# A change to a kernel

A Trainium2 kernel in raw Bass. Each change is traced through the code before it is run; then its result is given, and at the end why.

## The inputs

From the reference program:

~~~python
D_MODEL = 1024
BATCH = 1
SEQ = 512
DEPTH = 1
DEC_BATCH = 8
DEC_SEQ = 16
PAST_LEN = 1024
CHUNK = 64
GM_CHUNK = 128
GM_HEADS = 8
GM_HEAD_DIM = 128
GM_WIDTH = GM_HEADS * GM_HEAD_DIM
SSD_HEADS = 16
SSD_HEAD_DIM = 64
SSD_WIDTH = SSD_HEADS * SSD_HEAD_DIM
SSD_GROUPS = 2
SSD_STATE = 128
CONV_W = 4
CONV_DIM = SSD_WIDTH + 2 * SSD_GROUPS * SSD_STATE
D_MIX = GM_WIDTH + SSD_WIDTH
D_IN_PROJ = 2 * GM_WIDTH + SSD_WIDTH + CONV_DIM + SSD_HEADS
D_FF = 2816
N_MOD = 9
EPS = 1e-6
kernel_name = "hymba_gmlp_ssd_macaron_adaln_stream"
_drawn_inputs = setup_inputs
def setup_inputs(seed: int = 0) -> dict:
    key = jax.random.key(seed)
    ks = jax.random.split(key, 25)
    f32 = jnp.float32
    def nrm(k, shape, s):
        return jax.random.normal(k, shape, f32) * s
    dt0 = jnp.exp(jax.random.uniform(ks[17], (DEPTH, SSD_HEADS), f32, math.log(1e-3), math.log(1e-1)))
    return {
        "x_prompt": nrm(ks[0], (BATCH, SEQ, D_MODEL), 1.0),
        "x_sample": nrm(ks[1], (DEC_BATCH, DEC_SEQ, D_MODEL), 1.0),
        "state_ssm": nrm(ks[2], (DEPTH, DEC_BATCH, SSD_HEADS, SSD_HEAD_DIM, SSD_STATE), 0.1),
        "state_conv": nrm(ks[3], (DEPTH, DEC_BATCH, CONV_W - 1, CONV_DIM), 0.5),
        "c_prompt": nrm(ks[4], (BATCH, D_MODEL), 1.0),
        "c_sample": nrm(ks[5], (DEC_BATCH, D_MODEL), 1.0),
        "w_ada": nrm(ks[6], (DEPTH, D_MODEL, N_MOD * D_MODEL), 0.5 * D_MODEL ** -0.5),
        "b_ada": nrm(ks[7], (DEPTH, N_MOD * D_MODEL), 0.02),
        "norm_g": 1.0 + nrm(ks[8], (DEPTH, 3, D_MODEL), 0.02),
        "ffn_w1": nrm(ks[9], (DEPTH, 2, D_MODEL, 2 * D_FF), D_MODEL ** -0.5),
        "ffn_w2": nrm(ks[10], (DEPTH, 2, D_FF, D_MODEL), D_FF ** -0.5),
        "w_in": nrm(ks[11], (DEPTH, D_MODEL, D_IN_PROJ), D_MODEL ** -0.5),
        "gm_norm_g": 1.0 + nrm(ks[12], (DEPTH, GM_WIDTH), 0.02),
        "gm_ws": nrm(ks[13], (DEPTH, GM_HEADS, GM_CHUNK, GM_CHUNK), GM_CHUNK ** -0.5),
        "gm_b": 1.0 + nrm(ks[14], (DEPTH, GM_HEADS, GM_CHUNK), 0.02),
        "conv_w": nrm(ks[15], (DEPTH, CONV_W, CONV_DIM), CONV_W ** -0.5),
        "conv_b": nrm(ks[16], (DEPTH, CONV_DIM), 0.02),
        "dt_bias": dt0 + jnp.log(-jnp.expm1(-dt0)),
        "a_log": jnp.log(jax.random.uniform(ks[18], (DEPTH, SSD_HEADS), f32, 1.0, 16.0)),
        "d_skip": 1.0 + nrm(ks[19], (DEPTH, SSD_HEADS), 0.1),
        "ssd_norm_g": 1.0 + nrm(ks[20], (DEPTH, SSD_WIDTH), 0.02),
        "w_out": nrm(ks[21], (DEPTH, D_MIX, D_MODEL), D_MIX ** -0.5),
        "final_norm_g": 1.0 + nrm(ks[22], (D_MODEL,), 0.02),
        "w_ada_final": nrm(ks[23], (D_MODEL, 2 * D_MODEL), 0.5 * D_MODEL ** -0.5),
        "b_ada_final": nrm(ks[24], (2 * D_MODEL,), 0.02),
    }
def setup_inputs(seed=0):
    import zlib
    import numpy as np
    out = dict(_drawn_inputs(seed))
    spreads = {}
    factors = {'gm_norm_g': 8.398,
     'gm_b': 46.035,
     'd_skip': 5.295,
     'ssd_norm_g': 32.939,
     'final_norm_g': 2.875,
     'b_ada_final': 2.833}
    for name, (base, spread) in spreads.items():
        noise = np.random.default_rng([zlib.crc32(name.encode()), seed]).standard_normal(out[name].shape)
        drawn = base * np.exp(spread * noise) if base else spread * noise
        out[name] = __import__('jax').numpy.asarray(drawn.astype(out[name].dtype))
    for name, factor in factors.items():
        out[name] = (out[name] * factor).astype(out[name].dtype)
    return out
~~~

## The kernel

This version passes the check below. Parts that the changes do not touch are left out, as marked.

~~~python
from contextlib import ExitStack
import concourse.bass as bass
from concourse import mybir
F32 = mybir.dt.float32
F32R = mybir.dt.float32r
ACT = mybir.ActivationFunctionType
ALU = mybir.AluOpType
AX = mybir.AxisListType
P = 128
D_MODEL = 1024
SEQ = 512
DEC_BATCH = 8
DEC_SEQ = 16
TOK = SEQ + DEC_BATCH * DEC_SEQ
# ... lines 15 to 17 left out
ST = TT - 1
KD = D_MODEL // P
NSTR = 1 + DEC_BATCH
GRP = TOK // DEC_SEQ
D_FF = 2816
FF_TILES = D_FF // P
# ... lines 24 to 26 left out
KQ = KD // 2
WB = KQ * P
SLOTS = 7
HEADS = 16
# ... lines 31 to 47 left out
PAD_P = SEQ + CONV_W - 1
# ... lines 49 to 61 left out
ADA_COLS = 2 * P
ADA_FIRST = 2 * D_MODEL // ADA_COLS
FIRST_CHUNK = (0, 4, 2, 6, 1, 5, 3, 7)
FIRST_RAW = (2, 3, 4, 0, 1, 2, 3, 4)
FIRST_TILE = (0, 1, 4, 5, 2, 3, 6, 7)
FIRST_ROWS = {0: (0, 1), 1: (2, 3), 2: (4,), 3: (5,), 4: (6, 7)}
FIRST_COLS = {0: (0, 1), 1: (2, 3), 3: (4, 5), 4: (6, 7)}
ADA_MAIN = N_MOD * D_MODEL // ADA_COLS
ADA_ALL = (N_MOD + 2) * D_MODEL // ADA_COLS
DUOS = (ADA_ALL - ADA_FIRST) // 2
DUO_GAP = (12, 14)
def trunk_program(nc, x_prompt, x_sample, state_ssm, state_conv, c_prompt, c_sample, w_ada, b_ada, norm_g,
                  ffn_w1, ffn_w2, w_in, gm_norm_g, gm_ws, gm_b, conv_w, conv_b, dt_bias, a_log, d_skip,
# ... lines 75 to 81 left out
    def sem(name):
        return top.enter_context(nc.semaphore(name))
    xT = sb("xT", [P, KD * TOK])
# ... lines 85 to 87 left out
    raw = [sb("raw0", [P, 4 * WB], stack=wbuf)]
    slots = [sb(f"slot{i}", [P, 2 * WB], F32R, wbuf) for i in range(4)]
# ... lines 90 to 100 left out
    after = sb("after", [P, 2, P])
    after_r = sb("after_r", [P, 2, P], F32R)
    stream_of = sb("stream_of", [P, DEC_BATCH])
    rT = sb("rT", [P, TOK])
# ... lines 105 to 115 left out
    vecs = sb("vecs", [P, 3, HEADS])
# ... lines 117 to 123 left out
    plain = ExitStack()
    hidf = sb("hidf", [P, 2 * KQ * TOK], stack=plain)
    hnf = sb("hnf", [P, KQ * 3 * TOK], stack=plain)
    plain.close()
    hid_hi = sb("hid_hi", [P, KQ * TOK], F32R, reg)
    hid_lo = sb("hid_lo", [P, KQ * TOK], F32R, reg)
    tT = sb("tT", [P, KQ * 3 * TOK], F32R, reg)
    slots += [sb(f"slot{i}", [P, 2 * WB], F32R, reg) for i in range(4, SLOTS - 1)]
# ... lines 132 to 139 left out
    raw.append(sb("raw1", [P, 4 * WB], stack=reg))
    s1w = sb("s1w", [P, WB], stack=reg)
    s2w = sb("s2w", [P, WB], stack=reg)
    tst = sb("tst", [P, TOK], stack=reg)
    slots.append(sb(f"slot{SLOTS - 1}", [P, 2 * WB], F32R, reg))
# ... lines 145 to 196 left out
    sb("below_y", [P, 2 * KQ * TOK], stack=reg)
# ... lines 198 to 203 left out
    U_Z = U_X + CT
    U_V = U_Z + KD
    U_OG = U_V + 2 * KD
    U_OY = U_OG + KD
    U_END = U_OY + KD
    c_in, setup_in, tok_sq = sem("c_in"), sem("setup_in"), sem("tok_sq")
    vecs_in = sem("vecs_in")
    x_in = [sem(f"x_in{i}") for i in range(TT)]
    masks_done = sem("masks_done")
    pool_step, act_step, dve_step = sem("pool_step"), sem("act_step"), sem("dve_step")
    c_silu = sem("c_silu")
    c_tr, c_used, quads_done = sem("c_tr"), sem("c_used"), sem("quads_done")
    par_tr = sem("par_tr")
# ... lines 217 to 221 left out
        sem("ch_mm"), sem("ch_row"), sem("ch_tr"), sem("ch_sum"))
    mod_ready = sem("mod_ready")
    w_in_sb = [sem(f"w_in_sb{i}") for i in range(2)]
# ... lines 225 to 230 stand in the diff
    hnf_ready, t_sum, thi_ready, t_ready = sem("hnf_ready"), sem("t_sum"), sem("thi_ready"), sem("t_ready")
    acc_free = [sem(f"acc_free{i}") for i in range(2)]
# ... lines 233 to 279 left out
    def kxn(w, k, n):
        return w[:, 0:k * n].rearrange("p (k n) -> p k n", n=n)
# ... lines 282 to 312 left out
    h0Ts = [bcf[:, q * SSD_G:(q + 1) * SSD_G, 0:SEQ].rearrange("p a (b n) -> p a b n", n=P) for q in range(2)]
    dt_hl = [dt_zr, dt_er]
    silg, hidp = tmp[0], tmp[1]
    snaps = {"s0": sq[:, 0:HALF], "p7": sq[:, HALF:TOK], "s1": rT[:, 0:HALF], "s2": rT[:, HALF:TOK]}
# ... lines 317 to 321 left out
    def hn_f(f):
        kk, odd = f % KQ, f // KQ
        return hnf[:, kk * 3 * TOK + odd * TOK:kk * 3 * TOK + (odd + 1) * TOK]
# ... lines 325 to 327 left out
    def t1_f(kk):
        o = (kk // 2 * KQ + KQ - 1) * TOK + kk % 2 * HALF
        return hidf[:, o:o + HALF]
    def t1_two(q):
        return hidf[:, (q * KQ + KQ - 1) * TOK:(q * KQ + KQ) * TOK].rearrange("p (k x) -> p k x", k=2)
    def t34_f(kk):
        return (xadd, rT)[kk % 2]
# ... lines 335 to 343 left out
    b11, t1, b21, b22 = quarter(0, 0), quarter(0, 1), quarter(KQ, 0), quarter(KQ, 1)
    t2, t3, t4 = (t_block(j) for j in range(3))
    hout = [rT[:, 0:BANK], ssum[:, 0:BANK]]
# ... lines 347 to 349 left out
    w1 = ffn_w1[0].rearrange("a (k p) n -> a p k n", p=P)
# ... lines 351 to 360 left out
    PART_OF = [part for part, kh in enumerate(PARTS) for _ in range(kh)]
    BLK_PAIR, BLK_DOWN, JOB_PAIR, JOB_DOWN, JOB_END = [], [], [], [], []
    for part, kh in enumerate(PARTS):
# ... lines 364 to 369 left out
        JOB_END += [BLK_DOWN[-1] + KQ, BLK_DOWN[-1] + KD]
    NB, JOBS = JOB_END[-1], len(JOB_END)
    SLOT0, RAW0 = (2, 4), (0, 1)
    BLOCK = {}
    for p, b in enumerate(BLK_PAIR):
        for j in range(4 if p < PLAIN else SLOTS):
            BLOCK[b + j] = ("plain" if p < PLAIN else "wino", p, j)
    for part, b in enumerate(BLK_DOWN):
# ... lines 378 to 380 left out
    def job_of(b):
        kind, p, j = BLOCK[b]
        return JOB_PAIR[p] if kind != "down" else JOB_DOWN[p] + j // KQ
# ... lines 384 to 390 stand in the diff
                    n += 16 if q in JOB_DOWN or q - 1 in JOB_DOWN else 32
        return n
    def slot_of(fi, b, lo, cols):
        return slots[(b + SLOT0[fi]) % SLOTS][:, lo * WB:lo * WB + cols]
    def source_of(fi, b):
        kind, p, j = BLOCK[b]
        w = raw[raw_of(fi, job_of(b))]
        if kind == "down":
# ... lines 399 to 405 stand in the diff
        kind, p, j = BLOCK[b]
        if kind != "down":
            return slot_of(fi, b, lo, WB)
# ... lines 409 to 412 left out
    def third_beside(fi, part):
        return fi == 1 and PARTS[part] == KQ - 1
# ... lines 415 to 439 left out
        def done(self, ins):
            ins.then_inc(self.s, 1)
            self.n += 1
            v = self.n if self.i is None else self.i * self.per + (self.n - self.start * self.per)
            self.eng.wait_ge(self.s, v)
# ... lines 445 to 470 left out
    def _(sp):
        def first_col(col):
            return col if isinstance(col, int) else sp.snap(col)
        def load_unit(n, i, rows, col):
# ... lines 475 to 479 left out
            sp.dma_start(kxn(wraw[n % 2], k, P), rows[:, :, bass.ds(col, P)]).then_inc(w_in_sb[n % 2], 16)
        def load_duo(duo, js=range(2)):
            m = ADA_FIRST + 2 * duo
            src, c = (wada, m) if m < ADA_MAIN else (wadaf, m - ADA_MAIN)
            if duo == DUO_GAP[0] + 1:
                sp.wait_ge(blk_done, BLK_DOWN[-1])
            elif not lane_of(duo):
                wait(sp, d_mm, duo)
            for j in js:
                sp.dma_start(kxn(duo_raw(duo, j), KD, ADA_COLS),
                             src[:, :, (c + j) * ADA_COLS:(c + j + 1) * ADA_COLS]).then_inc(duo_in(duo, j)[0], 16)
        def load_job(fi, r):
            w = raw[raw_of(fi, r)]
            done = raw_in[raw_of(fi, r)]
            if r >= 2:
                sp.wait_ge(blk_lo, fi * NB + JOB_END[r - 2])
            if r in JOB_PAIR:
                p = JOB_PAIR.index(r)
                for d in range(2):
                    sp.dma_start(kxn(w[:, 2 * d * WB:2 * (d + 1) * WB], KD, P),
                                 w1[fi][:, :, d * D_FF + p * P:d * D_FF + (p + 1) * P]).then_inc(done, 16)
                return
# ... lines 502 to 507 stand in the diff
                if r in duos:
                    load_duo(duos[r])
        def load_two(n, src, col):
            def two(i):
                for d in range(2):
                    load_unit(n + d, i, src, i * (2 * P) + (col + d * P))
            return two
        def load_first(s):
            m, r = FIRST_CHUNK[s], FIRST_RAW[s]
            if r < 2:
                sp.wait_ge(xt_tr, 2 * r + 2)
                sp.wait_ge(tok_sq, 2 * r + 2)
            elif s >= 3:
                sp.wait_ge(ch_mm, FIRST_RAW.index(r) + 1)
            sp.dma_start(kxn(ada_raw[r], KD, ADA_COLS),
                         wada[:, :, m * ADA_COLS:(m + 1) * ADA_COLS]).then_inc(ada_in[r], 16)
        sp.dma_start(c_row[0:1, :], c_prompt).then_inc(c_in, 16)
        sp.dma_start(c_row[1:NSTR, :], c_sample).then_inc(c_in, 16)
        for c in range(TT):
            src = x_prompt[0, c * P:(c + 1) * P, :] if c < ST else x_sample.rearrange("b t d -> (b t) d")
# ... lines 528 to 541 stand in the diff
        load_unit(U_X, 0, win, COL_X)
        load_unit(U_X + 1, 0, win, COL_X + P)
        sp.wait_ge(blk_lo, NB)
# ... lines 545 to 571 left out
        sp.dma_start(gm_g[:, :], gm_norm_g[0].partition_broadcast(P)).then_inc(mix_in, 16)
        sp.dma_start(gm_bias[:, :], gm_b[0].rearrange("h t -> (h t)").partition_broadcast(P)).then_inc(mix_in, 16)
# ... lines 574 to 578 left out
        for i in range(KD // 2):
            load_two(U_OY, wout[:, KD:2 * KD, :], 0)(i)
            if i == 0:
                sp.wait_ge(unit_done, U_OY)
                load_job(1, 0)
# ... lines 584 to 588 left out
        load_job(1, 1)
        load_ffn(1, 2, {2: DUO_GAP[1] + 2, JOB_PAIR[5] + 2: DUO_GAP[1] + 3})
        y_s = y_sample.rearrange("b t d -> (b t) d")
        for n, (h, c) in enumerate(HALF_ROWS):
# ... lines 593 to 598 left out
    def _(pool):
        st = Steps(pool, pool_step)
        def select(t, pattern, mult, base):
            st.done(nc.gpsimd.affine_select(out=t, in_=t, pattern=pattern, compare_op=ALU.is_ge, fill=0.0,
                                            base=base, channel_multiplier=mult))
        st.done(nc.gpsimd.memset(ident[:, :], 0.0))
        st.done(nc.gpsimd.affine_select(out=ident[:, :], in_=ident[:, :], pattern=[[-1, P]],
# ... lines 606 to 611 left out
        st.done(nc.gpsimd.memset(stream_of[:, :], 1.0))
# ... lines 613 to 615 left out
            v = t[:, 1, :].rearrange("p (b t) -> p b t", t=DEC_SEQ)
            select(v, [[-DEC_SEQ, DEC_BATCH], [0, DEC_SEQ]], 1, 0)
            select(v, [[DEC_SEQ, DEC_BATCH], [0, DEC_SEQ]], -1, DEC_SEQ - 1)
# ... lines 619 to 624 stand in the diff
                nc.gpsimd.memset(ssum[:, :], 0.0).then_inc(ssum_zero, 1)
# ... lines 626 to 634 stand in the diff
                f = FIRST_TILE[j] if m == 0 else j if used0 else j // 2 + KQ * (j % 2)
                t = tms[f % 2][:, :] if used0 else hn_f(f)[:, SEQ:TOK]
                if used0 and f >= 2:
# ... lines 638 to 642 left out
                per_stream = [modc[:, q + f, 1:NSTR].unsqueeze(2).broadcast_to([P, DEC_BATCH, DEC_SEQ])
                              for q in (scale, shift)]
                if m == 0:
# ... lines 646 to 651 stand in the diff
                    st.done(nc.gpsimd.tensor_tensor(out=tv, in0=tv, in1=per_stream[0], op=ALU.mult))
                    nc.gpsimd.tensor_tensor(out=tv, in0=tv, in1=per_stream[1], op=ALU.add).then_inc(tms_ready, 1)
                    continue
                st.done(nc.gpsimd.tensor_tensor(out=tv, in0=by_stream(xT[:, f * TOK + SEQ:(f + 1) * TOK]),
# ... lines 656 to 658 left out
                st.done(nc.gpsimd.tensor_tensor(out=t, in0=t, in1=rT[:, SEQ:TOK], op=ALU.mult))
                to = tv
                if m == 1:
                    to = by_stream(tmp[f % 2][:, SEQ:TOK])
# ... lines 663 to 693 left out
        def z_samples(f):
            pool.wait_ge(x_ready, 2 * KD + f + 1)
            wait(pool, z_tr, f - 1)
            nc.gpsimd.tensor_tensor(out=by_stream(tmp[f % 2][:, SEQ:TOK]),
                                    in0=by_stream(xT[:, f * TOK + SEQ:(f + 1) * TOK]),
# ... lines 699 to 703 left out
    def _(pe):
        mm = nc.tensor.matmul
        def unit(n, i, hi, lo, k_ready, ks=None):
            p, kt = n % 2, KD
            wh, wl = (kxn(weights(n, i, t, kt * P), kt, P) for t in range(2))
# ... lines 709 to 712 left out
            for k in ks:
                k_ready(k)
                for t, (w, a) in enumerate(((wh, hi), (wh, lo), (wl, hi))):
# ... lines 716 to 721 left out
        def unit_by_halves(n, i, hi, lo, k_ready):
            p, kt = n % 2, KD
            wh, wl = kxn(whi[p], kt, P), kxn(wlo[p], kt, P)
            pe.wait_ge(wlo_done, i * 2 + (n + 1))
            wait(pe, acc_free[p], i + n // 2)
            for h in range(2):
                for k in range(kt):
                    if h == 0:
                        k_ready(k)
                    for t, (w, a) in enumerate(((wh, hi), (wh, lo), (wl, hi))):
# ... lines 732 to 736 left out
        def dt_rows(k):
            for t, a in enumerate((hn_hi, hn_lo)):
# ... lines 739 to 752 left out
        def mean_square(m):
# ... lines 754 to 759 left out
            if m == 4:
                pe.wait_ge(sq_ready, m * KD - 1)
                for c in range(TT):
                    mm(out[:, c * P:(c + 1) * P], rT[:, c * P:(c + 1) * P], ones_mean[:, 0:1].broadcast_to([P, P]),
                       start=False, stop=False)
            if j is not None:
                for c in range(TT):
                    if c == 0:
                        pe.wait_ge(sqhalf_ready, j + 1)
                    elif c == HALF // P:
# ... lines 770 to 781 left out
        def to_tokens(out, src, used, v):
            wait(pe, used, v)
            for c in range(TT):
                last = nc.tensor.transpose(out[:, c * P:(c + 1) * P], src[:, c * P:(c + 1) * P], ident[:, :])
# ... lines 786 to 800 left out
        pe.wait_ge(setup_in, 16 * 7)
# ... lines 802 to 808 left out
        def duo_rows(duo):
            for j in range(2):
                pe.wait_ge(*duo_in(duo, j))
            if duo == 0:
                pe.wait_ge(ch_sum, ADA_FIRST)
            elif not lane_of(duo):
                pe.wait_ge(d_row, duo)
            for kk in range(KQ):
                for j in range(2):
                    for kh in range(2):
                        k, q = kh * KQ + kk, 2 * j + kh
                        last = mm(q_rows[lane_of(duo)][q * QUAD:(q + 1) * QUAD, :], c_f32[:, k, :],
                                  kxn(duo_raw(duo, j), KD, ADA_COLS)[:, k, :], start=(kk == 0), stop=(kk == KQ - 1))
# ... lines 822 to 831 left out
        def cond_rows(bank, raw):
            for k in range(KD):
                q = k % (P // QUAD)
                last = mm(ch_rows[bank][q * QUAD:(q + 1) * QUAD, :], c_f32[:, k, :], kxn(raw, KD, ADA_COLS)[:, k, :],
# ... lines 836 to 850 left out
        def keep_clock(n):
            for _ in range(n):
                mm(acc[1][:, 0:2 * P], ident[:, :], upto[:, :, :].rearrange("p a b -> p (a b)"), start=True, stop=True)
        def plain_first(fi):
            g = fi * NB
            order = [j // 2 + KQ * (j % 2) for j in range(KD)] if fi else FIRST_TILE
            rows, cols = (FIRST_ROWS, FIRST_COLS) if fi == 0 else ({}, {})
            for j, k in enumerate(order):
                odd, kk = divmod(k, KQ)
                for s in rows.get(j, ()):
                    first_rows(s)
# ... lines 862 to 871 stand in the diff
                        pe.wait_ge(blk_lo if lo else blk_hi, g + b + 1)
                    ends = (d, lo, a) in ((0, 0, hn_lo), (1, 1, hn_hi))
                    w = slot_of(fi, b, lo, WB)[:, kk * P:(kk + 1) * P]
# ... lines 875 to 879 left out
        def plain_pair(fi, p):
            b = BLK_PAIR[p]
            for d in range(2):
                for odd in range(2):
                    j = 2 * d + odd
                    pe.wait_ge(blk_lo, fi * NB + b + j + 1)
                    if odd == 0:
                        pe.wait_ge(silu_done if d == 0 else hidp_done, fi * N_PAIR + p)
                    whi_, wlo_ = (slot_of(fi, b + j, lo, WB) for lo in range(2))
                    for kk in range(KQ):
                        k = odd * KQ + kk
                        for t, (w, a) in enumerate(((whi_, hn_hi), (whi_, hn_lo), (wlo_, hn_hi))):
# ... lines 892 to 896 left out
        def product(fi, b, out, block, first):
            pe.wait_ge(blk_lo, fi * NB + b + 1)
            whi_, wlo_ = (slot_of(fi, b, lo, WB) for lo in range(2))
            for kk in range(KQ):
                a_hi, a_lo = block(kk)
                for t, (w, a) in enumerate(((whi_, a_hi), (whi_, a_lo), (wlo_, a_hi))):
                    last = mm(out, w[:, kk * P:(kk + 1) * P], a, start=(first and kk == 0 and t == 0),
                              stop=(kk == KQ - 1 and t == 2), skip_group_check=not first)
            last.then_inc(blk_done, 1)
        def wino_pair(fi, p, cols):
# ... lines 907 to 911 left out
            if p == PLAIN:
                pe.wait_ge(silu_done, fi * N_PAIR + p)
                pe.wait_ge(t_ready, 6 * fi + KQ)
            elif PART_OF[p] != PART_OF[p - 1]:
# ... lines 916 to 926 left out
            if p == PLAIN:
                pe.wait_ge(t_ready, 6 * fi + KQ + 2)
# ... lines 929 to 932 left out
        def first_downs(fi, part):
            b, kt, third = fi * NB + BLK_DOWN[part], PARTS[part], third_beside(fi, part)
            other = kt - 1 if kt == KQ - 1 else kt - 2
            pe.wait_ge(hid_ready, fi * N_PAIR + PART0[part] + kt - 1)
            for stretch in range(2):
                for d in range(3 if third else 2):
# ... lines 939 to 943 left out
                    if 0 in ks:
# ... lines 945 to 947 left out
                        elif d == 1:
                            pe.wait_ge(c_sum, 3 * (wino_before(fi, PART0[part] + kt - 1) + 1))
                    elif d == 0:
# ... lines 951 to 973 left out
        def shift_row(kind, fs=range(KD)):
            pe.wait_ge(down_used, 2 * len(PARTS) * KD - 1 + kind)
            for f in fs:
                v = sh_wide[:, f * P:(f + 1) * P] if kind else modc[:, 9 * KD + f, 0:1].broadcast_to([P, P])
                last = nc.tensor.transpose(shift_rows[kind][:, f * P:(f + 1) * P], v, ident[:, :])
            last.then_inc(r_tr, 1)
        def down(fi, part, d):
# ... lines 981 to 995 left out
            for j, (k, t, h) in enumerate(ks):
# ... lines 997 to 1006 left out
        def ffn(fi):
            cols = None
            for part, kh in enumerate(PARTS):
                for p in range(PART0[part], PART0[part] + kh):
                    if p == 0:
                        plain_first(fi)
                    elif p < PLAIN:
# ... lines 1014 to 1050 left out
        def conv_tr_tile(p, i, j, src=None):
            pe.wait_ge(xcv_ready, i * 2 + (j + 1))
            to_tokens(pB, tmp[p] if src is None else src, conv_tr_used, i * 2 + j).then_inc(conv_tr, 1)
# ... lines 1054 to 1094 left out
        for q, mask in enumerate((upto, after)):
# ... lines 1096 to 1137 left out
        for s in range(LAST_P):
# ... lines 1139 to 1141 left out
            def inner(k, s=s):
# ... lines 1143 to 1147 left out
                elif k == YO_AT and s + 1 == LAST_P:
# ... lines 1149 to 1173 left out
        def state_y(j):
# ... lines 1175 to 1182 left out
            for odd in range(2):
                for q in range(DEC_BATCH // 2):
                    b = 2 * q + odd
                    last = mm(y_bank[g][q * PAIR:(q + 1) * PAIR, BANK + jj * P:BANK + (jj + 1) * P],
                              cblk[g][:, b * PAIR:(b + 1) * PAIR], h0Ts[j % 2][:, b // 4, b % 4, :],
                              start=(odd == 0), stop=(odd == 1))
# ... lines 1189 to 1226 left out
        def ws_tile(h):
# ... lines 1228 to 1230 left out
            for dst, src in ((pB, wst), (pC, wsb)):
                last = nc.tensor.transpose(dst[:, h * P:(h + 1) * P], src[:, h, :], ident[:, :])
# ... lines 1233 to 1249 left out
        def ws_two(k):
            if k < Y_LAG:
                y_tile(KD - Y_LAG + k)
            elif k < Y_LAG + KD // 2:
# ... lines 1254 to 1294 left out
    def _(act):
        st = Steps(act, act_step)
# ... lines 1297 to 1307 left out
        def done(n, i=0):
            act.wait_ge(unit_done, i * 2 + (n + 1))
        def blk(fi, b):
            if b >= NB:
                return
# ... lines 1313 to 1318 stand in the diff
                act.wait_ge(blk_done, fi * NB + b - SLOTS + 1)
            elif fi:
                act.wait_ge(unit_done, U_OY if b < 3 else U_END)
            A(slot_as(fi, b, 0), source_of(fi, b), ACT.Copy).then_inc(blk_hi, 1)
# ... lines 1323 to 1326 left out
        def copy_r(m):
            src = pC if m else acc[0]
            act.wait_ge(r_tr, 2 * m + 1)
            A(rT[:, SEQ:TOK], src[:, SEQ:TOK], ACT.Copy).then_inc(rs_ready, 1)
            act.wait_ge(r_tr, 2 * m + 2)
            A(rT[:, 0:SEQ], src[:, 0:SEQ], ACT.Copy).then_inc(rinv_ready, 1)
        def sqrt_table():
            A(warm[:, :], eps_t[:, :], ACT.Sqrt)
        def z_prompt(f):
            wait(act, z_tr, f - 1)
            A(tmp[f % 2][:, 0:SEQ], xT[:, f * TOK:f * TOK + SEQ], ACT.Copy, scale=modc[:, 10 * KD + f, 0:1]
# ... lines 1338 to 1342 left out
        def last_square(m, ready):
            act.wait_ge(xhalf_ready, LAST_SQUARE[m] + 1)
            A(half_of(sq, 0), half_of(tile(xT, KD - 1), 0), ACT.Square).then_inc(sqhalf_ready, 1)
            act.wait_ge(x_ready, ready)
            A(half_of(sq, 1), half_of(tile(xT, KD - 1), 1), ACT.Square).then_inc(sq_ready, 1)
# ... lines 1348 to 1356 left out
        def shifted(fi, order, j, shift):
            t, k = hn_f(order[j])[:, 0:SEQ], shift + order[j]
            act.wait_ge(prod_ready, prod0[0] + j + 1)
            if fi == 0:
                act.wait_ge(mod_ready, j // 2 + 1)
            A(t, t, ACT.Identity, bias=modc[:, k, 0:1], scale=modc[:, KD + k, 0:1]).then_inc(hnf_ready, 1)
        def high(fi, order, j):
            act.wait_ge(hnf_ready, fi * KD + j + 1)
            act.wait_ge(tms_ready, tms0[0] + j + 1)
            A(tile(hn_hi, order[j]), hn_f(order[j]), ACT.Copy).then_inc(nhi_ready, 1)
        def norm_first():
            def row(s):
                act.wait_ge(ch_mm, s + 1)
                wait(act, ch_tr, s - 1)
# ... lines 1371 to 1386 stand in the diff
                shifted(0, FIRST_TILE, j + 1, 0)
                if j + 2 < KD:
                    row(j + 2)
                high(0, FIRST_TILE, j + 1)
# ... lines 1391 to 1395 left out
        def norm_ffn(shift):
            order = [j // 2 + KQ * (j % 2) for j in range(KD)]
            shifted(1, order, 0, shift)
            high(1, order, 0)
            shifted(1, order, 1, shift)
            for j in range(1, KD):
                if j + 1 < KD:
                    shifted(1, order, j + 1, shift)
# ... lines 1404 to 1408 left out
        act.dma_start(b_row[0:N_MOD * KD, :], b_ada[0].rearrange("(r c) -> r c", c=P)).then_inc(setup_in, 16)
        act.dma_start(b_row[N_MOD * KD:MODT, :], b_ada_final.rearrange("(r c) -> r c", c=P)).then_inc(setup_in, 16)
        for r, src in ((R_NORM, norm_g[0].rearrange("a (r c) -> (a r) c", c=P)),
                       (R_FINAL, final_norm_g.rearrange("(r c) -> r c", c=P)),
                       (R_SSDN, ssd_norm_g[0].rearrange("(r c) -> r c", c=P)),
# ... lines 1414 to 1421 stand in the diff
            c_cols = pB[:, 0:KD * NSTR].rearrange("p (k c) -> p k c", c=NSTR)
            A(c_f32[:, :, 0:NSTR], c_cols, ACT.Copy).then_inc(c_used, 1)
        for c in range(TT):
# ... lines 1425 to 1438 left out
        def t_high(fi, kk):
            act.wait_ge(t_sum, 3 * (KQ * fi + kk + 1))
# ... lines 1441 to 1492 left out
        def ffn(fi, squares):
            last_part = len(PARTS) - 1
            for part, kh in enumerate(PARTS):
                for p in range(PART0[part], PART0[part] + kh):
                    if p < PLAIN:
                        plain_pair(fi, p)
                    else:
                        wino_pair(fi, p)
                    if p in DUO_ROWS[fi]:
                        duo_row(DUO_ROWS[fi][p])
                if part == last_part and fi == 0:
                    act.wait_ge(vecs_in, 48)
                    st.done(A(vecs[:, 1, :], vecs[:, 1, :], ACT.Exp))
                if part == last_part:
                    sqrt_table()
                for d in range(KD):
                    blk(fi, BLK_DOWN[part] + d + 7)
# ... lines 1510 to 1521 left out
                    A((rT if fi == 1 and d % 2 == 0 else sq)[:, :], tile(xT, d), ACT.Square).then_inc(sq_ready, 1)
# ... lines 1523 to 1543 left out
        def softplus():
            act.wait_ge(dt_z_ready, 1)
            st.done(A(dt_e[:, :], dt_z[:, :], ACT.Abs))
            st.done(A(dt_e[:, :], dt_e[:, :], ACT.Exp, scale=-1.0))
            A(dt_e[:, :], dt_e[:, :], ACT.Ln, bias=1.0).then_inc(dt_e_ready, 1)
        def xbc_in(n, i, j):
# ... lines 1550 to 1554 left out
            A(xpad[b][:, 3 + HALF:PAD_P], acc[p][:, BANK:BANK + SEQ - HALF], ACT.Copy)
            A(by_stream(xpad[b][:, PAD_P:PAD], PAD_S)[:, :, 3:PAD_S],
              by_stream(acc[p][:, BANK + SEQ - HALF:BANK + HALF]), ACT.Copy).then_inc(acc_free[p], 1)
        def xbc_out(n, i, j):
# ... lines 1559 to 1565 left out
            A(dst[:, 0:SEQ], cacc[:, 0:SEQ], ACT.Silu)
            A(by_stream(dst[:, SEQ:TOK]), by_stream(cacc[:, PAD_P:PAD], PAD_S)[:, :, 0:DEC_SEQ],
# ... lines 1568 to 1670 left out
        def y_square(j):
            act.wait_ge(sq_added, j + ADDED0[2])
            A(rT[:, :].rearrange("p (c n) -> p c n", c=TT), ytm3[:, :, bass.ds(j * P, P)], ACT.Square
# ... lines 1674 to 1712 left out
        for f in range(KD):
# ... lines 1714 to 1722 left out
            A(sq[:, :], tile(xT, f), ACT.Square).then_inc(sq_ready, 1)
# ... lines 1724 to 1737 left out
    def _(dve):
        V = nc.vector
        st = Steps(dve, dve_step)
# ... lines 1741 to 1747 left out
        def done(n, i=0):
            dve.wait_ge(unit_done, i * 2 + (n + 1))
        def add_gated(n, i, f, q, count_x):
# ... lines 1751 to 1756 left out
            x = tile(xT, f)
# ... lines 1758 to 1760 left out
            else:
                st.done(ins)
# ... lines 1763 to 1766 left out
        def gated_samples(a, q, f):
            g = gate[:, q, (f + 1) * GRP - DEC_BATCH:(f + 1) * GRP].unsqueeze(2).broadcast_to([P, DEC_BATCH, DEC_SEQ])
            V.tensor_tensor(out=by_stream(xadd[:, SEQ:TOK]), in0=by_stream(a[1][:, SEQ - HALF:HALF]), in1=g,
                            op=ALU.mult)
        def add_samples(x):
            return V.tensor_tensor(out=x[:, SEQ:TOK], in0=x[:, SEQ:TOK], in1=xadd[:, SEQ:TOK], op=ALU.add)
        def add_gated_by_halves(m, a, q, finished, used, after_first_half):
            x = tile(xT, KD - 1)
# ... lines 1775 to 1779 left out
            gated_prompt(x, a, q, KD - 1, HALF, SEQ).then_inc(used[0], 1)
# ... lines 1781 to 1784 left out
        def first_sums(fi, b):
# ... lines 1786 to 1788 left out
            w = raw[raw_of(fi, job_of(b))]
            a11, a21, a22 = w[:, 0:WB], w[:, 2 * WB:3 * WB], w[:, 3 * WB:4 * WB]
            dve.wait_ge(raw_in[raw_of(fi, job_of(b))], raw_count(fi, job_of(b)))
# ... lines 1792 to 1798 left out
        def blk(fi, b):
            if b >= NB:
                return
            kind, p, j = BLOCK[b]
            w = raw[raw_of(fi, job_of(b))]
            if kind == "wino":
                n = wino_before(fi, p)
                first_sums(fi, b)
                if j == 1:
                    if n:
                        dve.wait_ge(blk_lo, last_low[2])
                    dve.wait_ge(s_sum, 4 * n + 2)
                    s_add(s2w[:, :], s1w[:, :], w[:, 0:WB], ALU.subtract)
                if j == 3:
                    dve.wait_ge(s_sum, 4 * n + 3)
                    dve.wait_ge(blk_lo, fi * NB + b - 2)
                    s_add(w[:, 0:WB], w[:, WB:2 * WB], s2w[:, :], ALU.subtract)
            dve.wait_ge(blk_hi, fi * NB + b + 1)
            V.tensor_tensor(out=slot_as(fi, b, 1), in0=source_of(fi, b), in1=slot_as(fi, b, 0).bitcast(F32),
                            op=ALU.subtract).then_inc(blk_lo, 1)
            if kind == "wino":
                last_low[j] = fi * NB + b + 1
# ... lines 1821 to 1826 left out
        def times_r(f, n=TOK):
            V.tensor_tensor(out=hn_f(f)[:, 0:n], in0=xT[:, f * TOK:f * TOK + n], in1=rT[:, 0:n], op=ALU.mult
                            ).then_inc(prod_ready, 1)
        def low(j, f):
            dve.wait_ge(nhi_ready, nhi0[0] + j + 1)
            V.tensor_tensor(out=tile(hn_lo, f), in0=hn_f(f), in1=tile(hn_hi, f).bitcast(F32), op=ALU.subtract
                            ).then_inc(hn_ready, 1)
        def norm_first():
            dve.wait_ge(rinv_ready, 1)
            for f in FIRST_TILE[0:KQ]:
                times_r(f, SEQ)
            first_scale(0)
# ... lines 1839 to 1852 stand in the diff
            order = [j // 2 + KQ * (j % 2) for j in range(KD)]
            dve.wait_ge(rinv_ready, m + 1)
            times_r(order[0], SEQ)
            times_r(order[1])
            for j, f in enumerate(order):
# ... lines 1858 to 1861 left out
        def norm(m, shift, scale):
            dve.wait_ge(rinv_ready, m + 1)
            def prod(f):
                V.scalar_tensor_tensor(out=tmp[f % 2][:, 0:SEQ], in0=xT[:, f * TOK:f * TOK + SEQ],
                                       scalar=modc[:, scale + f, 0:1], in1=rT[:, 0:SEQ],
# ... lines 1867 to 1884 left out
        for c in range(TT):
            dve.wait_ge(xt_tr, c + 1)
            V.tensor_copy(xT[:, :].rearrange("p (f t) -> p f t", t=TOK)[:, :, c * P:(c + 1) * P],
# ... lines 1888 to 1893 left out
        def duo_sum(duo):
            dve.wait_ge(d_tr, duo + 1 + int(duo in DUO_GAP))
            base = 2 * ADA_FIRST + 4 * duo
# ... lines 1897 to 1899 left out
            st.done(V.tensor_tensor(out=out, in0=part[:, 0], in1=bias.broadcast_to([P, 2, 2, NSTR]), op=ALU.add))
# ... lines 1901 to 1917 left out
        def spread_gate(q, factor):
# ... lines 1919 to 1923 left out
            st.done(V.tensor_scalar(out=g[:, :, GRP - DEC_BATCH:GRP], in0=v[:, :, 1:NSTR],
                                    scalar1=factor, scalar2=None, op0=ALU.mult))
        def t_sums(fi, kk):
            a, b, n = hn_f(kk), hn_f(kk + KQ), 3 * (KQ * fi + kk)
# ... lines 1928 to 1940 left out
        def t1_low(fi):
            for q in range(2):
                dve.wait_ge(thi_ready, 6 * fi + KQ + q + 1)
# ... lines 1944 to 2004 left out
        def down(fi, part, d, q, between):
# ... lines 2006 to 2014 left out
            x = tile(xT, d)
            gated_samples(a, q, d)
            gated_prompt(x, a, q, d, 0, HALF)
            gated_prompt(x, a, q, d, HALF, SEQ).then_inc(down_used, 1)
# ... lines 2019 to 2022 left out
            else:
                st.done(ins)
        def ffn(fi, q, sq0):
            cols = None
            for part, kh in enumerate(PARTS):
# ... lines 2028 to 2044 left out
                for d in range(KD):
                    down(fi, part, d, q, lambda: add_square(sq0 + KD - 2 - fi, sq))
                    if part == len(PARTS) - 1 and fi == 1:
                        if d == KD - 1:
                            dve.wait_ge(x_ready, 2 * KD + d + 1)
                            dve.wait_ge(z_tr, d - 1)
                            V.tensor_scalar(out=tmp[d % 2][:, 0:SEQ], in0=xT[:, d * TOK:d * TOK + SEQ],
                                            scalar1=modc[:, 10 * KD + d, 0:1], scalar2=None, op0=ALU.mult
                                            ).then_inc(prod_ready, 1)
                    if part == len(PARTS) - 1 and 0 < d < KD - 1:
                        if fi == 0:
                            add_square(sq0 + d - 1)
                        elif d < KD - 2:
                            add_square(sq0 + d - 1, (rT, sq)[(d - 1) % 2])
# ... lines 2059 to 2080 left out
        st.done(V.tensor_copy(dtw[:, :, 0:QUAD], dtw_raw[:, :, :]))
# ... lines 2082 to 2086 left out
        def xbc(n, i, j):
# ... lines 2088 to 2092 left out
            V.tensor_copy(t[:, 0:3], xpad[b][:, SEQ:PAD_P])
            st.done(V.tensor_copy(t[:, 3:TAIL].rearrange("p (b k) -> p b k", k=3),
# ... lines 2095 to 2097 left out
            st.done(V.tensor_scalar(out=cacc[:, 0:CONV_N], in0=xpad[b][:, 0:CONV_N], scalar1=w[0],
                                    scalar2=par[:, bass.ds(i * 2 + (R_CB + j), 1)], op0=ALU.mult, op1=ALU.add))
            for k in range(1, CONV_W):
                ins = V.scalar_tensor_tensor(out=cacc[:, 0:CONV_N], in0=xpad[b][:, k:k + CONV_N], scalar=w[k],
                                             in1=cacc[:, 0:CONV_N], op0=ALU.mult, op1=ALU.add)
                if k + 1 < CONV_W:
                    st.done(ins)
# ... lines 2105 to 2107 left out
            elif j == 0:
# ... lines 2109 to 2113 left out
        st.done(V.memset(cacc[:, CONV_N:PAD], 0.0))
# ... lines 2115 to 2121 left out
        repeat(dve, st, 8, 2, XT_ // 2, x_pair)
        per_head = [vecs[:, q, :].unsqueeze(1).broadcast_to([P, TT, HEADS]) for q in range(3)]
        by_tile = lambda t: t[:, :].rearrange("p (c h) -> p c h", h=HEADS)
        for j in range(XT_, CT):
            if j == DT_AT:
# ... lines 2127 to 2130 left out
                st.done(V.tensor_scalar(out=vecs[:, 1, :], in0=vecs[:, 1, :], scalar1=-1.0, scalar2=None,
                                        op0=ALU.mult))
            if j == DT_AT + 1:
                dve.wait_ge(dt_e_ready, 1)
                st.done(V.scalar_tensor_tensor(out=dt_v[:, :], in0=dt_z[:, :], scalar=0.0, in1=dt_e[:, :],
# ... lines 2136 to 2149 left out
        def make_xdt(s):
            c, g, h0, x = parts(s)
            wait(dve, y_mm, s)
            st.done(V.tensor_tensor(out=heads(xdt), in0=heads(x), in1=wide(dt_v[:, h0:h0 + HG]), op=ALU.mult))
# ... lines 2154 to 2159 left out
        def make_skip(s):
            c, g, h0, x = parts(s)
            wait(dve, y_done, s)
            ins = V.tensor_tensor(out=heads(yt2), in0=heads(x), in1=wide(vecs[:, 2, g * HG:(g + 1) * HG]),
                                  op=ALU.mult)
            if c == 0:
                st.done(ins)
        def add_before(s):
# ... lines 2168 to 2171 left out
            st.done(V.tensor_tensor(out=yt2, in0=yt2, in1=yt1, op=ALU.add))
# ... lines 2173 to 2184 left out
        for a, b, src in ((0, n_p, pB[:, :]), (n_p, TT * SSD_G, pC[:, BANK:BANK + SSD_G * P])):
            V.tensor_tensor(out=cbm[:, a:b, :], in0=src.rearrange("p (s n) -> p s n", n=P),
# ... lines 2187 to 2189 left out
        for s in range(ST * SSD_G):
# ... lines 2191 to 2202 left out
            if c:
                st.done(V.tensor_tensor(out=heads(hs), in0=heads(hs), in1=wide(expo[:, 2, h0:h0 + HG]), op=ALU.mult))
# ... lines 2205 to 2214 left out
        def make_cblk(g):
            C = bcf[:, SSD_G + g, SEQ:TOK].rearrange("p (q t) -> p q t", t=PAIR)
# ... lines 2217 to 2220 left out
        def state_decay(j):
            dve.wait_ge(h0_tr, j + 1)
            st.done(V.tensor_tensor(out=h1(j), in0=h1(j), op=ALU.mult,
# ... lines 2224 to 2234 left out
        st.done(V.memset(hst[:, 0:SSD_G * CBLK], 0.0))
# ... lines 2236 to 2266 left out
        st.done(V.memset(ssum[:, :], 0.0))
# ... lines 2268 to 2278 left out
        for kind, src in enumerate((pB, pC)):
# ... lines 2280 to 2416 left out
~~~

## The check

Each version is built for the chip and then run in the instruction-level simulator with its race detector on. The run must end, and the outputs must be finite and agree with the reference within bounds. A version can fail by a data race, a semaphore race, a deadlock, NaN or inf, wrong values, a read of memory that it has not written, or a refusal by the build. The simulator fills memory that was never written with NaN and refuses most reads of bytes that still belong to an earlier tile. The race detector takes semaphore waits and drains, with what follows from them, as order. Queue order serves between TensorE's matmuls and transposes, except in the row-tile case below; on another engine it does not order a compute instruction's write after an earlier compute instruction's read, whatever the distance. It also counts as data races, when nothing orders them, two engines on one PSUM bank and 32-partition quadrant, reads included; two matmuls from different row tiles of one tiling mode into one bank and quadrant; and two Pool instructions in which different Q7 cores both read or both write the same 16 partitions, the cores being counted from each operand's start partition. A wait on an engine's compute instruction covers its earlier compute instructions. Most reads of SBUF or PSUM bytes last written under another tensor's name are refused, padding included.

## Change 1, to the kernel above

~~~diff
--- before.py
+++ after.py
@@ -225,6 +225,7 @@
     whi_done, wlo_done = sem("whi_done"), sem("wlo_done")
     unit_done = sem("unit_done")
     raw_in = [sem(f"raw_in{i}") for i in range(2)]
+    first_in = raw_in
     blk_hi, blk_lo, blk_done, s_sum = sem("blk_hi"), sem("blk_lo"), sem("blk_done"), sem("s_sum")
     snap, c_sum, silu_done, hidp_done, down_used = (
         sem("snap"), sem("c_sum"), sem("silu_done"), sem("hidp_done"), sem("down_used"))
@@ -384,7 +385,7 @@
     def raw_of(fi, r):
         return (r + RAW0[fi]) % 2
     def raw_count(fi, r):
-        n = 0
+        n = 32 * raw_of(fi, r)
         for s in range(fi + 1):
             for q in range(JOBS if s < fi else r + 1):
                 if raw_of(s, q) == raw_of(fi, r):
@@ -399,7 +400,8 @@
             c = j % KQ
             return w[:, 0:PARTS[p] * WB].rearrange("p (k n) -> p k n", n=WB)[:, :, c * P:(c + 1) * P]
         if kind == "plain":
-            return w[:, j * WB:(j + 1) * WB]
+            c = (0, 2, 1, 3)[j] if p == 0 else j
+            return w[:, c * WB:(c + 1) * WB]
         return (w[:, 0:WB], w[:, 2 * WB:3 * WB], s2w[:, :], w[:, 3 * WB:4 * WB], s1w[:, :], w[:, WB:2 * WB],
                 w[:, 0:WB])[j]
     def slot_as(fi, b, lo):
@@ -502,6 +504,11 @@
             part = next(q for q, first in enumerate(JOB_DOWN) if r - first in (0, 1))
             h0, kh, c = PART0[part], PARTS[part], (r - JOB_DOWN[part]) * WB
             sp.dma_start(kxn(w, kh, WB), w2[fi, :, h0:h0 + kh, c:c + WB]).then_inc(done, 16)
+        def load_first_weights(odd):
+            for d in range(2):
+                c = 2 * d + odd
+                sp.dma_start(kxn(raw[raw_of(0, 0)][:, c * WB:(c + 1) * WB], KQ, P),
+                             w1[0][:, odd * KQ:(odd + 1) * KQ, d * D_FF:d * D_FF + P]).then_inc(first_in[odd], 16)
         def load_ffn(fi, r0, duos):
             for r in range(r0, JOBS):
                 load_job(fi, r)
@@ -528,14 +535,19 @@
             sp.dma_start(x_row[c][:, :], src).then_inc(x_in[c], 16)
         for s in range(2):
             load_first(s)
-        load_job(0, 0)
-        for s in range(2, ADA_FIRST):
+        load_first_weights(0)
+        for s in range(2, 4):
+            load_first(s)
+        load_first_weights(1)
+        for s in range(4, ADA_FIRST):
             load_first(s)
         sp.wait_ge(par_tr, 1)
         sp.wait_ge(c_tr, 1)
         load_job(0, 1)
         sp.wait_ge(ch_mm, ADA_FIRST)
         load_duo(0)
+        for q, src in enumerate((dt_bias, a_log, d_skip)):
+            sp.dma_start(vecs[:, q, :], src[0].partition_broadcast(P)).then_inc(vecs_in, 16)
         load_ffn(0, 2, {JOB_PAIR[g] + 2 + int(g < N_PAIR - 1 and PART_OF[g + 1] != PART_OF[g]): duo + 1
                         for g, duo in DUO_ROWS[0].items()})
         load_duo(DUO_GAP[0] + 1)
@@ -619,6 +631,10 @@
         select(stream_of[:, :], [[-DEC_SEQ, DEC_BATCH]], 1, 0)
         select(stream_of[:, :], [[DEC_SEQ, DEC_BATCH]], -1, DEC_SEQ - 1)
         nc.gpsimd.memset(eps_t[:, :], EPS).then_inc(masks_done, 1)
+        def first_product(j):
+            f = FIRST_TILE[j]
+            st.done(nc.gpsimd.tensor_tensor(out=hn_f(f)[:, SEQ:TOK], in0=xT[:, f * TOK + SEQ:(f + 1) * TOK],
+                                            in1=rT[:, SEQ:TOK], op=ALU.mult))
         def norm_samples(m, used0, shift, scale):
             wait(pool, rms_mm, m)
             if m != 4:
@@ -626,9 +642,8 @@
             if m == 0:
                 pool.wait_ge(xt_done, TT)
                 pool.wait_ge(rs_ready, 1)
-                for f in FIRST_TILE:
-                    st.done(nc.gpsimd.tensor_tensor(out=hn_f(f)[:, SEQ:TOK], in0=xT[:, f * TOK + SEQ:(f + 1) * TOK],
-                                                    in1=rT[:, SEQ:TOK], op=ALU.mult))
+                first_product(0)
+                first_product(1)
             else:
                 pool.wait_ge(mod_ready, (0, 5, 5, 5, 6)[m])
             for j in range(KD):
@@ -646,6 +661,8 @@
                     pool.wait_ge(mod_ready, j // 2 + 1)
                     st.done(nc.gpsimd.tensor_tensor(out=tv, in0=tv, in1=per_stream[0], op=ALU.mult))
                     nc.gpsimd.tensor_tensor(out=tv, in0=tv, in1=per_stream[1], op=ALU.add).then_inc(tms_ready, 1)
+                    if j + 2 < KD:
+                        first_product(j + 2)
                     continue
                 if m == 3 and j:
                     pool.wait_ge(prod_ready, 2 * KD + j + 1)
@@ -862,10 +879,10 @@
                 for s in cols.get(j, ()):
                     first_cols(s)
                 if fi == 0 and j == 0:
-                    keep_clock(6)
+                    keep_clock(4)
                 pe.wait_ge(nhi_ready, 2 * fi * KD + j + 1)
                 for d, lo, a in ((0, 0, hn_hi), (0, 1, hn_hi), (1, 0, hn_hi), (0, 0, hn_lo), (1, 0, hn_lo), (1, 1, hn_hi)):
-                    b = 2 * d + odd
+                    b = 2 * odd + d
                     if a is hn_lo and d == 0:
                         pe.wait_ge(hn_ready, 2 * fi * KD + j + 1)
                     if a is hn_hi and kk == 0:
@@ -1313,6 +1330,8 @@
             kind, p, j = BLOCK[b]
             if kind == "wino" and j in S_AT:
                 act.wait_ge(s_sum, 4 * wino_before(fi, p) + S_AT[j])
+            elif fi == 0 and kind == "plain" and p == 0:
+                act.wait_ge(first_in[j // 2], 32)
             else:
                 act.wait_ge(raw_in[raw_of(fi, job_of(b))], raw_count(fi, job_of(b)))
             if b >= SLOTS:
@@ -1371,16 +1390,16 @@
                 A(ada_row[s % 2][:, :], ch_rows[s % 2], ACT.Copy).then_inc(ch_row, 1)
             row(0)
             row(1)
-            shifted(0, FIRST_TILE, 0, 0)
             blk(0, 0)
             blk(0, 1)
+            shifted(0, FIRST_TILE, 0, 0)
             high(0, FIRST_TILE, 0)
-            blk(0, 2)
-            blk(0, 3)
             shifted(0, FIRST_TILE, 1, 0)
             high(0, FIRST_TILE, 1)
             row(2)
             row(3)
+            blk(0, 2)
+            blk(0, 3)
             for j in range(2, KD, 2):
                 shifted(0, FIRST_TILE, j, 0)
                 high(0, FIRST_TILE, j)
@@ -1414,8 +1433,6 @@
                        (R_CW, conv_w[0].rearrange("a (r c) -> (a r) c", c=P)),
                        (R_CB, conv_b[0].rearrange("(r c) -> r c", c=P))):
             act.dma_start(p_row[r:r + src.shape[0], :], src).then_inc(setup_in, 16)
-        for q, src in enumerate((dt_bias, a_log, d_skip)):
-            act.dma_start(vecs[:, q, :], src[0].partition_broadcast(P)).then_inc(vecs_in, 16)
         def copy_c():
             act.wait_ge(masks_done, 1)
             act.wait_ge(c_tr, 1)
@@ -1839,14 +1856,16 @@
             blk(0, 0)
             blk(0, 1)
             low(0, FIRST_TILE[0])
-            blk(0, 2)
-            blk(0, 3)
             low(1, FIRST_TILE[1])
             for f in FIRST_TILE[KQ:KD]:
                 times_r(f, SEQ)
             for j in range(2, KD, 2):
                 first_scale(j // 2)
+                if j == 2:
+                    blk(0, 2)
                 low(j, FIRST_TILE[j])
+                if j == 2:
+                    blk(0, 3)
                 low(j + 1, FIRST_TILE[j + 1])
             nhi0[0] += KD
         def norm_ffn(m):
~~~

### Trace

1. Hunks in order.
 - `first_in = raw_in`: an alias, no new semaphore.
 - `raw_count` starts at `32 * raw_of(fi, r)`.
 - `source_of`: for pair 0, j picks column block (0,2,1,3)[j] of `raw`.
 - New `load_first_weights(odd)`: two DMAs into raw[0], counted on `first_in[odd]`.
 - SP order: `load_job(0, 0)` becomes the two halves, with `load_first(2)` and `load_first(3)` between them; the `vecs` loads move here from ACT.
 - Pool: `first_product(j)` runs two tiles ahead instead of eight products up front.
 - PE: `keep_clock(4)`; `b = 2 * odd + d`.
 - ACT `blk`: pair 0 of fi 0 waits `first_in[j // 2]` at 32.
 - ACT `norm_first`: blocks 0 and 1 earlier, 2 and 3 later.
 - ACT loses the `vecs` DMAs.
 - DVE `norm_first`: blocks 2 and 3 move beside `low(2)` and `low(3)`.

2. Weight layout. `load_first_weights(odd)` writes column block c = 2d+odd from rows `odd*KQ:(odd+1)*KQ` and columns `d*D_FF` onward. For odd=0, c is 0 and 2; for odd=1, c is 1 and 3. `load_job`'s form put KD=8 k-tiles at 2d*WB, so its block 2d+odd holds the same rows. ACT block j=0..3 reads c=0,2,1,3, that is (d,odd) = (0,0),(1,0),(0,1),(1,1). PE uses b=2*odd+d: 0,1,2,3 for the same pairs. Destination slices are 4*128 wide per block, in range. For fi=1 the whole pair comes through `load_job` with the same layout and the same permutation. Values agree.

3. Counts. raw_of(0,0)=(0+0)%2=0, so raw[0] is right for job 0. raw_in[0] gets 2*16=32 from odd=0, and raw_count(0,0)=0+32. raw_in[1] gets 32 from odd=1, which lands in raw[0] although it counts on raw_in[1]. Job 1 has raw_of=1, so raw_count(0,1)=32+32=64, matching 32 from the first half plus 32 from `load_job(0, 1)`. Later jobs on raw_in[1] keep the offset of 32, and those on raw_in[0] have none. The totals agree, so no wait hangs on a count.

4. Could raw_in[1] reach 32 from the wrong DMAs? ACT's block 2 does `act.wait_ge(first_in[j // 2], 32)` with j=2, so it waits raw_in[1] at 32. The increments on raw_in[1] are two DMAs of `load_first_weights(1)`, 16 each, and then those of `load_job(0, 1)`, where `done = raw_in[raw_of(fi, r)]` is also raw_in[1]. If `load_job(0, 1)` can be issued before ACT has passed that wait, 16 from each group could meet it.

5. What holds SP before `load_job(0, 1)`: `load_first(4..7)`, then `par_tr` at 1, then `c_tr` at 1. FIRST_RAW=(2,3,4,0,1,2,3,4).
 - s=4: r=1, waits `xt_tr` and `tok_sq` at 4.
 - s=5: r=2, index 0, waits `ch_mm` at 1.
 - s=6: r=3, waits 2.
 - s=7: r=4, waits 3.
 `c_tr` at 1 precedes the conditioning copies. In `load_job`, `if r >= 2` excludes r=1, so no `blk_lo` wait applies. The strongest printed hold tied to the rows is `ch_mm` at 3.

6. Does `ch_mm` at 3 imply ACT's wait? In `plain_first`, FIRST_ROWS gives rows 0,1 at j=0, rows 2,3 at j=1, row 4 at j=2. Row 2, the third, comes at j=1, where the tile is k=1 with odd=0. PE's first wait on block 2 (`blk_hi` at 3) comes at j=2, k=4, kk=0, odd=1. So three rows done says nothing of block 2. ACT runs `row(2)`, `row(3)`, then `blk(0, 2)`; `row(3)` needs `ch_mm` at 4, one more than SP needs. SP can therefore pass 3 while ACT is still short of its wait. The line setting `par_tr` is left out; its name and the `setup_in` load tie it to the parameter transposes, and no printed line ties it to block 2.

7. Does queue order save it? Both groups are issued from SP, the first earlier. The Trainium skill's page "DMA: Bandwidth & Descriptors" states that completion is not FIFO per issuing engine, and warns that two DMAs in flight sharing a semaphore can let a wait pass before the first has landed. SP never waits raw_in[1] itself. Hence 16 from the d=0 load of odd=1 and 16 from a job 1 load can meet 32 while block 3's weights are missing. Different increments can meet one wait. In likely timing the early loads land first, so values would be right; the ordering defect stays.

8. Is raw_in[0] open to the same? Its next increments come from job 2, which waits `blk_lo` at JOB_END[0], after blocks 0..3 were converted; ACT's wait for block 0 lies before that. Closed. Job 1's own wait of 64 on raw_in[1] needs every increment issued so far. The next job on raw[1] has r=3 and waits `blk_lo` at JOB_END[1]. Closed.

9. Deadlock. ACT: rows 0 and 1, blocks 0 and 1 (raw_in[0], loaded after s=0,1 with no new wait), shifted 0, high 0, shifted 1, high 1, rows 2 and 3, blocks 2 and 3. The second half sits behind `load_first(3)`, which waits `xt_tr` and `tok_sq` at 2, input work done before the rows. DVE: blocks 0, 1, low 0, low 1, `first_scale(1)`, block 2, low 2, block 3, low 3. PE at j=2 needs `blk_hi` 3, `blk_lo` 3, `blk_hi` 4, hn_ready 3, `blk_lo` 4, in an order DVE supplies. Blocks 2 and 3 on ACT do not wait on DVE, and `shifted(…,2)` needs mod_ready 2 from `first_scale(1)`, ahead of block 2 on DVE. No cycle in printed lines.

10. Pool. Trip j=0 uses product 0, then makes product 2; trip 5 makes product 7; trips 6 and 7 make none. Each product ends with `st.done`, two trips before its use. Tile f's columns SEQ:TOK are distinct per f, so the unwaited add of trip j and `first_product(j + 2)` touch different bytes. The last product precedes tms_ready 8, which ACT's final `high` awaits; the `rT` snapshots belong to later FFN products that need those tiles. Closed.

11. `vecs`: three DMAs on SP, total 48, and ACT waits `vecs_in` at 48 before the Exp. Same tensor, distinct rows q. SP is behind `ch_mm` at 8, which PE reaches in `plain_first`. Closed. `keep_clock(4)` only shortens a repeated matmul.

12. Ranking. The only fault found is raw_in[1], shared by the second half of pair 0 and job 1 with a partial wait at 32. It exists on every schedule as a missing order. The detector should report that the 32 can be met by different increments. A data race on raw[0] is the same defect seen through memory and stands second. The forecast is a semaphore race.

Verdict before the run: it fails with a semaphore race (chance of passing: 8 in 100).

### Result

The version failed with a semaphore race.

~~~text
SemaphoreRace: Activation (I-10667) waits for semaphore $140 raw_in1 >= 32, which can be met by SP (I-67) (incremented it to 16), SP (I-68) (incremented it to 32) and also by SP (I-80) (incremented it to 48), SP (I-81) (incremented it to 64): on hardware the wait may pass after either.
~~~

## Trying a fix

Steps 4 to 7 found it. The message names raw_in1 >= 32, met by I-67 and I-68, likely the odd=1 loads, or with I-80 and I-81, likely job 1's. No semaphore is free for a split, so job 1 has to wait until blk_hi is 4.

~~~diff
--- before.py
+++ after.py
@@ -544,4 +544,5 @@
         sp.wait_ge(par_tr, 1)
         sp.wait_ge(c_tr, 1)
+        sp.wait_ge(blk_hi, 4)
         load_job(0, 1)
         sp.wait_ge(ch_mm, ADA_FIRST)
~~~

ACT raises blk_hi to 4 with block 3, behind both of its waits on raw_in[1] at 32, so the increments of job 1 come after those waits; the totals keep their offset. The new risk is a deadlock. Block 3 needs ch_mm at 4, and SP has by then issued every chunk load and both weight halves, so none is seen. A hidden fault in the moved Pool products or vecs loads remains possible. Chance of passing: 89 in 100.

The patched version passed the check.

The run confirms that ordering job 1's increments behind ACT's waits at 32 clears the race; the patched version was not run on a chip. This cures the fault. It gives up the overlap of `load_job(0, 1)` with the conversion of blocks 2 and 3. "No semaphore is free for a split" is not shown by any printed line, so "has to wait" is too strong. By the rule below, `blk_hi` at 3 should already be enough: it follows ACT's wait for block 2, and so also the increments that the wait for block 3 counts. That variant was not run. The message's ids were matched to loads partly across left-out lines.

## Why change 1 failed

For a wait for at least a count, an increment that the wait did not count is safe when it is ordered after the wait, or after the increments that the wait counted. Before the change each of the first two jobs counted on its own semaphore, and `load_job` holds later jobs with `blk_lo`. After the change the second half of pair 0 and job 1 both counted on `raw_in[1]`, and SP could issue job 1 before ACT had passed its wait at 32. A chip could convert weights not yet in `raw[0]`; not run.

The trace in hindsight. The forecast was right, by the real cause. Steps 4 to 7 decided it. Step 6 rested in part on the left-out setter of `par_tr`, and step 10 closed the `rT` snapshots without a printed line. Step 3 misnames the 32 on `raw_in[1]`: it comes from the odd=1 half, the second, not from the first. Step 10 is wrong that every product ends two trips before its use: products 0 and 1 are made just before the loop. Neither slip changes the verdict. The result settles the doubt over `par_tr`: it does not order job 1 behind ACT's wait. The failing run stopped at this race and did not test steps 8 to 11; the patched version keeps the reordering on Pool, DVE and PE, the moved `vecs` loads and the offset in `raw_count`, and it passed with them together.

To carry over. When a load is split and part of it counts on a semaphore that a later load also uses, check that the later load's increments are ordered after the consumer's smaller wait, or after the increments that this wait counts. Adjusting the total protects only the wait for the full total.
